# A change to a kernel

A Trainium2 kernel in raw Bass. Each change is traced through the code before it is run; then its result is given, and at the end why.

## The inputs

From the reference program:

~~~python
D_MODEL = 1024
BATCH = 1
SEQ = 256
DEPTH = 1
HEAD_DIM = 64
N_MOBA_HEADS = 6
N_DIFF_HEADS = 6
N_SB_HEADS = 6
DIFF_QK_DIM = HEAD_DIM // 2
MOBA_BLOCK = 256
MOBA_TOPK = 3
MOBA_Q_CHUNK = 64
Q_BLOCK = 128
D_FF = 2816
N_BRANCH = 3
LN_EPS = 1e-5
SUBLN_EPS = 1e-5
MOBA_W = N_MOBA_HEADS * HEAD_DIM
DIFF_QK_W = N_DIFF_HEADS * 2 * DIFF_QK_DIM
DIFF_V_W = N_DIFF_HEADS * HEAD_DIM
SB_W = N_SB_HEADS * HEAD_DIM
IN_SIZES = (MOBA_W, MOBA_W, MOBA_W, DIFF_QK_W, DIFF_QK_W, DIFF_V_W, SB_W, SB_W, SB_W, N_BRANCH * D_MODEL)
N_IN = 3 * MOBA_W + 2 * DIFF_QK_W + DIFF_V_W + 3 * SB_W + N_BRANCH * D_MODEL
F32 = jnp.float32
DEPTH_2 = 2
N_A_LAYERS = DEPTH_2 // 2
N_B_LAYERS = DEPTH_2 - N_A_LAYERS
CONV_WIDTH = 3
N_HEADS = 16
HEAD_DIM_2 = D_MODEL // N_HEADS
N_KV_GROUPS = 4
HEADS_PER_GROUP = N_HEADS // N_KV_GROUPS
CMP_BLOCK = 32
CMP_STRIDE = 16
CMP_HIDDEN = 4 * HEAD_DIM_2
SEL_BLOCK = 64
N_SELECT = 16
WINDOW = 512
N_KV_SLOTS = 6
QUERY_CHUNK = 32
EPS = 1e-6
def setup_inputs(seed=0):
    out = dict(first_inputs(seed))
    for name, value in second_inputs(seed + 1).items():
        if name != "x":
            out[name + "_2"] = value
    return out
def setup_inputs(seed=0):
    import zlib
    import numpy as np
    out = dict(_drawn_inputs(seed))
    spreads = {}
    factors = {'b_gate': 8.0,
     'diff_lambda': 3.325,
     'diff_subln_g': 8.0,
     'ffn_norm_2': 3.505,
     'kv_norm_2': 8.0,
     'cmp_pos_2': 2.876,
     'cmp_b1_2': 41.066,
     'k_norm_2': 8.0,
     'q_norm_2': 8.0}
    for name, (base, spread) in spreads.items():
        noise = np.random.default_rng([zlib.crc32(name.encode()), seed]).standard_normal(out[name].shape)
        drawn = base * np.exp(spread * noise) if base else spread * noise
        out[name] = __import__('jax').numpy.asarray(drawn.astype(out[name].dtype))
    for name, factor in factors.items():
        out[name] = (out[name] * factor).astype(out[name].dtype)
    return out
~~~

## The kernel

This version passes the check below. Parts that the changes do not touch are left out, as marked.

~~~python
from contextlib import ExitStack
import concourse.bass as bass
from concourse import mybir
F32 = mybir.dt.float32
F32R = mybir.dt.float32r
BF16 = mybir.dt.bfloat16
ALU = mybir.AluOpType
ACT = mybir.ActivationFunctionType
AX = mybir.AxisListType
P = 128
D = 1024
KC = D // P
S = 256
NT = S // P
# ... lines 15 to 21 left out
HD = 64
BW = 384
BC = BW // P
# ... lines 25 to 33 left out
GROUPS = 4
PER_GROUP = 4
# ... lines 36 to 45 left out
def two_block_kernel(nc, t, out):
# ... lines 47 to 50 left out
    with ExitStack() as ctx:
        def sb(name, shape, dt=F32):
            return ctx.enter_context(nc.sbuf_tensor(name, shape, dt))
        def sem(name):
            return ctx.enter_context(nc.semaphore(name))
# ... lines 56 to 62 left out
        z_sb = sb("z_sb", [P, NT, D])
# ... lines 64 to 72 left out
        causal = sb("causal", [P, P], BF16)
# ... lines 74 to 76 left out
        ident_b = sb("ident_b", [P, P], BF16)
        cols = sb("cols", [P, 80])
        bank = [ctx.enter_context(nc.psum_tensor(f"bank{i}", [P, 512], F32)) for i in range(8)]
        Y = [[bank[2], bank[3]], [bank[6], bank[7]]]
# ... lines 81 to 99 left out
        k_sel = sb("k_sel", [P, 2, S])
        k_win = sb("k_win", [P, 2, S])
        v_sel = sb("v_sel", [P, NT, S])
        v_win = sb("v_win", [P, NT, S])
# ... lines 104 to 106 left out
        v_cmp = sb("v_cmp", [P, GROUPS, PER_GROUP * HD])
        xc_hi, xc_lo, hid_row, cmp_w2, hid, hid_v, key_sq, key_ms, cmp_bias, kc_sq, kc_ms = layer_memory([
# ... lines 109 to 111 left out
            ("hid_v", [P, 2, GROUPS, PER_GROUP, 32], F32),
# ... lines 113 to 116 left out
        wg, wg_hi, wg_lo, branch_gate, q_ms, qT, sel_p, sel_pT, cmp_p, cmp_pT, cmp_mask, cmp_valid, cmp_row, sel_max, sel_sum, \
            sel_coef, sel_add = layer_memory([
                ("wg", [P, KC, 3 * NQ], F32), ("wg_hi", [P, KC, 3 * NQ], F32R), ("wg_lo", [P, KC, 3 * NQ], F32R),
                ("branch_gate", [P, NT, 3 * NQ], F32), ("q_ms", [P, 2, 2, NQ], F32),
                ("qT", [P, 2, PER_GROUP, S], F32),
# ... lines 122 to 124 left out
                ("sel_max", [P, 2, 8], F32), ("sel_sum", [P, 2, NT, PER_GROUP], F32), ("sel_coef", [P, 2, NT, PER_GROUP], F32),
                ("sel_add", [P, 512], F32)])
        q_n = sel_pT[:].rearrange("p a b c -> p (a b c)")[:, 0:NT * D].rearrange("p (t n c) -> p t n c", t=NT, n=2)
        gate_rows = sel_add[0:3 * NQ, 0:S]
        cmp_l = sel_add[:].rearrange("p (t h n) -> p t h n", t=NT, h=NQ)
# ... lines 130 to 215 left out
        cmp_masked = sem("cmp_masked")
# ... lines 217 to 227 left out
        cmp_exped = sem("cmp_exped")
        cmp_weighted = sem("cmp_weighted")
        cmpT_psum = sem("cmpT_psum")
# ... lines 231 to 236 stand in the diff
        selT_psum = sem("selT_psum")
        selT_act = sem("selT_act")
        selT_dve = sem("selT_dve")
        sel_out = sem("sel_out")
        attended = sem("attended")
# ... lines 242 to 284 left out
        def operand(n):
            return x_sb if n in (0, 1, 2) else z_sb
# ... lines 287 to 298 left out
        def normed_at(n, tt, which=None):
# ... lines 300 to 305 left out
        QKV = {"q, k of moba": ([(0, 256), (256, 256)], 4, 0), "k of moba, q of diff": ([(512, 256), (1152, 256)], 4, 4),
# ... lines 307 to 310 left out
        TILES = [("v of moba, sb",), ("v of diff",), ("q, k of moba",), ("k of moba, q of diff",), ("q, k of diff",),
                 ("gate", MOBA, 0), ("gate", MOBA, 1), ("q, k of sb",), ("branch", MOBA, 0), ("branch", MOBA, 1),
                 ("k, v of sb",), ("gate", DIFF, 0), ("gate", DIFF, 1), ("branch", DIFF, 0), ("branch", DIFF, 1),
                 ("gate", STICK, 0), ("gate", STICK, 1), ("branch", STICK, 0), ("branch", STICK, 1)]
        MIX_SLABS = [(i, kh) for i, what in enumerate(TILES[:16]) for kh in range(1 if what[0] == "branch" else 2)]
# ... lines 316 to 321 left out
        MOBA_GATED = MIX_SLABS.index((TILES.index(("gate", MOBA, 1)), 1))
# ... lines 323 to 337 left out
        def ends(d):
            tile, kh = MIX_SLABS[d]
            return tile if kh == 1 or TILES[tile][0] == "branch" else None
        def branch_slab(b, half):
            return MIX_SLABS.index((TILES.index(("branch", b, half)), 0))
# ... lines 343 to 350 left out
        Q_IN = [[0, 1], [6, 7]]
        Q_T = [[1, 2], [6, 7]]
        SCORES = [[3, 4, 5], [0, 1, 2]]
# ... lines 354 to 359 stand in the diff
            both = t["ffn_w_gate_up_2"][(f - 2) // 2, (f - 2) % 2]
            return both[:, 0:FF], both[:, FF:2 * FF], t["ffn_w_down_2"][(f - 2) // 2, (f - 2) % 2]
        def half_rows(w, kh):
# ... lines 363 to 365 left out
        def width_of(k):
            n = max(m for m in range(len(phases)) if first_slab[m] <= k)
            d = k - first_slab[n]
            narrow = phases[n] == MIXER and d < len(MIX_SLABS) and TILES[MIX_SLABS[d][0]][0] in ("v of diff", "branch")
# ... lines 370 to 372 left out
        def _(sp):
# ... lines 374 to 415 left out
            for n, kind in enumerate(phases):
                s0 = first_slab[n]
                if kind == FFN:
                    gate, up, down = ffn_weights(ffn_number[n])
                    def gate_up(j, kh):
                        def pieces(slot):
                            dst = raw[:, slot, :].rearrange("p (k n) -> p k n", k=4)
                            at = slice(256 * j, 256 * (j + 1))
                            return [(dst[:, :, 0:256], half_rows(gate, kh)[:, :, at]),
# ... lines 425 to 430 left out
                    if n == 0:
                        for at, src in ((CONV_W, t["conv_w_2"][0].rearrange("w (k p) -> (w k) p", p=P)),
                                        (POS, t["cmp_pos_2"].rearrange("a (c q) d -> (a c) (q d)", q=2)),
                                        (CMP_B, t["cmp_b1_2"].rearrange("a (b p) -> (a b) p", p=P))):
                            sp.dma_start(z_sb[at:at + src.shape[0], 0, 0:P], src).then_inc(loaded_rows, 16)
                        for at, src in ((Q_NORM, t["q_norm_2"]), (K_NORM, t["k_norm_2"]), (SUBLN, t["diff_subln_g"])):
                            for twice in range(2):
                                sp.dma_start(z_sb[at:at + src.shape[0], 0, twice * HD:(twice + 1) * HD], src).then_inc(loaded_rows, 16)
                        sp.dma_start(z_sb[:, 1, 0:P], t["diff_lambda"][0].rearrange("a d -> (a d)").partition_broadcast(P)).then_inc(loaded_lam, 16)
# ... lines 440 to 445 left out
                elif kind == MIXER:
                    w = t["w_in"][0]
                    for d, (tile, kh) in enumerate(MIX_SLABS):
# ... lines 449 to 453 left out
                        if what[0] == "gate":
                            c0 = GATE0 + what[1] * D + what[2] * 512
                            load(s0 + d, columns(w, kh, [(c0, 256), (c0 + 256, 256)]))
                        elif what[0] == "branch":
# ... lines 458 to 479 left out
                elif kind == KV:
                    w = t["kv_w_2"]
                    for d, (pair, kh) in enumerate(((1, 0), (1, 1), (2, 0), (0, 0), (0, 1), (2, 1))):
                        load(s0 + d, columns(w, kh, [(512 * pair, 256), (512 * pair + 256, 256)]))
# ... lines 484 to 512 left out
        def _(pool):
# ... lines 514 to 518 left out
            pool.tensor_copy(ident_b[:], ident[:]).then_inc(consts, 1)
# ... lines 520 to 580 left out
        def _(act):
# ... lines 582 to 588 left out
            def split_to(k):
                while highs[0] <= k:
                    split(highs[0])
                    highs[0] += 1
# ... lines 593 to 631 left out
            for n, kind in enumerate(phases):
                s0 = first_slab[n]
                if kind == MIXER:
                    def tile_out(tile):
                        what = TILES[tile]
                        if what[0] in QKV:
                            _, blocks, first = QKV[what[0]]
# ... lines 639 to 787 left out
                if kind == KV:
# ... lines 789 to 795 left out
                    def keys_out(slot, used):
                        v = (v_sel, v_win)[slot]
# ... lines 798 to 833 left out
                if kind == NSA:
                    act.wait_ge(loaded_wg, 16)
                    nc.scalar.activation(wg_hi[:], wg[:], ACT.Copy).then_inc(wg_high, 1)
                    def squares(j, tt):
# ... lines 838 to 841 left out
                        nc.scalar.activation(z_sb[:, tt, 512 * j:512 * (j + 1)], bank[Q_IN[j][tt]][:], ACT.Square).then_inc(q_squared, 1)
# ... lines 843 to 849 left out
                    def exponentials(w):
                        act.wait_ge(sel_neg, w + 1)
                        if w >= 2:
                            act.wait_ge(selT_psum, w - 1)
                            act.wait_ge(sel_weighed, w - 1)
                        for tt in range(NT):
                            for r in range(PER_GROUP):
                                b, at = score_place(tt, r)
                                ins = nc.scalar.activation(sel_p[:, w % 2, b, at], bank[SCORES[w % 2][b]][:, at], ACT.Exp,
                                                           bias=sel_max[:, w % 2, tt * PER_GROUP + r:tt * PER_GROUP + r + 1],
                                                           accum_out=sel_sum[:, w % 2, tt, r:r + 1])
                        ins.then_inc(sel_exped, 1)
                    def transposed_weights(w):
                        act.wait_ge(selT_psum, w + 1)
                        if w >= 2:
                            act.wait_ge(sel_out, w - 1)
                        for b in range(2):
                            ins = nc.scalar.activation(sel_pT[:, w % 2, b, :], bank[SCORES[w % 2][b]][:], ACT.Copy)
                        ins.then_inc(selT_act, 1)
                    exponentials(0)
                    act.wait_ge(gates_out, 1)
# ... lines 871 to 881 stand in the diff
                            .then_inc(cmpT_ready, 1)
# ... lines 883 to 888 stand in the diff
                if kind == FFN:
                    f = ffn_number[n]
                    def hidden(j):
# ... lines 892 to 936 left out
        def _(dve):
# ... lines 938 to 950 left out
            def split_to(k):
                while lows[0] <= k:
                    split(lows[0])
                    lows[0] += 1
            def evacuate_input(index, order=TOKENS_FIRST, first=0):
                for place, (tt, q, src) in enumerate(order, first):
# ... lines 957 to 961 left out
            def add_output(n, tt, factor, y_at):
# ... lines 963 to 965 left out
                for half in range(2):
# ... lines 967 to 971 left out
                    if has_ln(n):
                        ins = nc.vector.scalar_tensor_tensor(out=part, in0=part, scalar=ALPHA / factor, in1=y,
                                                             op0=ALU.mult, op1=ALU.add)
                    else:
                        ins = nc.vector.scalar_tensor_tensor(out=part, in0=y, scalar=factor, in1=part,
                                                             op0=ALU.mult, op1=ALU.add)
# ... lines 978 to 982 left out
            def layer_norm(n, tt, factor):
# ... lines 984 to 988 left out
                nc.vector.tensor_scalar(stats[:, 4 * tt + 2:4 * tt + 3], stats[:, 4 * tt + 1:4 * tt + 2], LN_EPS / factor ** 2, None,
                                        ALU.add).then_inc(spread, 1)
            def layer_norm_apply(n, tt):
# ... lines 992 to 998 left out
                for half, done in enumerate((first_half, normed)):
                    at = slice(half * 512, (half + 1) * 512)
                    nc.vector.scalar_tensor_tensor(out=x_sb[:, tt, at], in0=x_sb[:, tt, at], scalar=rstd, in1=gain[:, 1, at],
                                                   op0=ALU.mult, op1=ALU.add).then_inc(done, 1)
            def rms_norm(n, tt):
                mean = stats[:, 10 + 2 * tt:11 + 2 * tt]
                for half in range(2):
                    dve.wait_ge(squared, 2 * (NT * rms_uses[n] + tt) + half + 1)
                    if half == 0:
                        step(nc.vector.tensor_scalar(mean, stats[:, 8 + tt:9 + tt], 1.0 / D, RMS_EPS, ALU.mult, ALU.add))
                    else:
                        nc.vector.scalar_tensor_tensor(out=mean, in0=stats[:, 14 + tt:15 + tt], scalar=1.0 / D, in1=mean,
                                                       op0=ALU.mult, op1=ALU.add).then_inc(spread, 1)
                dve.wait_ge(rstd_ready, normed_at(n, tt, RMS))
                dve.wait_ge(gain_loaded[2], 16 * (rms_uses[n] + 1))
                for half, done in enumerate((input_half, normed)):
                    at = slice(half * 512, (half + 1) * 512)
                    nc.vector.scalar_tensor_tensor(out=z_sb[:, tt, at], in0=x_sb[:, tt, at], scalar=stats[:, 11 + 2 * tt:12 + 2 * tt],
# ... lines 1017 to 1045 left out
            def small_parameters():
                dve.wait_ge(loaded_lam, 16)
                lf = z_sb[:, 1, 0:P].rearrange("p (a b d) -> p a b d", a=2, b=2)
                dots = z_sb[:, 1, P:P + HD].rearrange("p (a d) -> p a d", a=2)
                step(nc.vector.tensor_tensor(dots, lf[:, :, 0, :], lf[:, :, 1, :], ALU.mult))
                nc.vector.tensor_reduce(lam_col[:, 0:2], dots, AX.X, ALU.add).then_inc(lam_dots, 1)
                dve.wait_ge(lam_exp, 1)
                step(nc.vector.tensor_tensor(lam_col[:, 4:5], lam_col[:, 3:4], lam_col[:, 2:3], ALU.subtract))
                step(nc.vector.tensor_scalar(lam_col[:, 5:6], lam_col[:, 4:5], -LAMBDA_INIT, None, ALU.add))
                step(nc.vector.tensor_scalar(lam_col[:, 6:7], cols[:, SUBLN:SUBLN + 1], 1.0 - LAMBDA_INIT, None, ALU.mult))
            minus_lam, out_gain = lam_col[:, 5:6], lam_col[:, 6:7]
            for n, kind in enumerate(phases):
                s0 = first_slab[n]
                if kind == MIXER:
                    def tile_out(tile):
# ... lines 1061 to 1068 left out
                        elif what[0] == "gate":
# ... lines 1070 to 1075 left out
                            for tt in range(NT):
                                nc.vector.tensor_tensor(gates[:, tt, at], src[tt][:], b_gate[:, b, at], ALU.add).then_inc(gate_sum, 1)
                            dve.wait_ge(gate_sum, 4 * b + 2 * half + 2)
                            nc.vector.engine_nop().then_inc(pair_read[tile % 2], 2)
                        elif what[0] == "branch":
# ... lines 1081 to 1083 left out
                            for tt in range(NT):
# ... lines 1085 to 1088 left out
                                else:
                                    dve.wait_ge(merged, 4 * b)
                                    step(nc.vector.tensor_tensor(gates[:, tt, at], gates[:, tt, at], src[tt][:], ALU.mult))
                                    nc.vector.tensor_tensor(y, y, gates[:, tt, at], ALU.add).then_inc(merged, 1)
# ... lines 1093 to 1144 left out
                    def pair_spread(p):
                        dve.wait_ge(o_sums, p - BC + 1)
                        nc.vector.tensor_scalar(ms_of[p % 2], bank[7][:, S:2 * S], 1.0 / HD, SUBLN_EPS, ALU.mult, ALU.add).then_inc(o_spread, 1)
# ... lines 1148 to 1203 left out
                    tile_out(TILES.index(("branch", STICK, 0)))
                    split_to(s0 + 34)
                    tile_out(TILES.index(("gate", STICK, 1)))
                    evacuate_input(inputs_before(n) + 1, MERGED_FIRST[0:2])
                    tile_out(TILES.index(("branch", STICK, 1)))
# ... lines 1209 to 1211 left out
                if kind == CONV:
                    nc.vector.memset(conv_v[:, :, 0:2], 0.0)
                    split_to(s0 + 7)
                    for j in range(4):
# ... lines 1216 to 1222 left out
                        for k in (2 * j, 2 * j + 1):
# ... lines 1224 to 1226 left out
                            for tap in (1, 0):
                                step(nc.vector.scalar_tensor_tensor(out=a, in0=conv_v[:, k, tap:tap + S], scalar=w[tap],
                                                                    in1=a, op0=ALU.mult, op1=ALU.add))
# ... lines 1230 to 1239 left out
                if kind == KV:
# ... lines 1241 to 1259 left out
                    def keys_spread(slot):
                        dve.wait_ge(key_squared, NT * (slot + 1))
                        ms = key_ms[:, slot, 0, :]
                        step(nc.vector.tensor_reduce(ms, key_sq[:, slot, :, :].rearrange("p t (g d) -> p (t g) d", g=GROUPS), AX.X, ALU.add))
                        nc.vector.tensor_scalar(ms, ms, 1.0 / HD, RMS_EPS, ALU.mult, ALU.add).then_inc(key_spread, 1)
                    def keys_norm(slot):
                        dve.wait_ge(key_rstd, slot + 1)
                        dve.wait_ge(values_ready, NT * (slot + 1))
                        for tt in range(NT):
                            each = key_ms[:, slot, 1, tt * GROUPS:(tt + 1) * GROUPS].unsqueeze(2).to_broadcast([P, GROUPS, HD])
                            src = bank[2 * slot + tt][:, 0:S]
                            ins = nc.vector.tensor_tensor(key_n[:, slot, tt, :].rearrange("p (g d) -> p g d", g=GROUPS),
                                                          src.rearrange("p (g d) -> p g d", g=GROUPS), each, ALU.mult)
# ... lines 1273 to 1291 left out
                    for kv in range(2):
                        split_to(s0 + 11 + kv)
                        dve.wait_ge(hidT_psum, kv + 1)
                        for hb in range(2):
                            c0 = CMP_B + 2 * kv + hb
                            ins = nc.vector.tensor_tensor(cmp_bias[:, kv, hb:hb + 1], hidden_of(kv, hb)[:, GROUPS * 16:GROUPS * 16 + 1],
                                                          cols[:, c0:c0 + 1], ALU.add)
                        ins.then_inc(bias_ready, 1)
                    dve.wait_ge(hid_ready, 4)
                    for hb in range(2):
                        for r in range(PER_GROUP):
# ... lines 1303 to 1306 left out
                    nc.vector.tensor_scalar(kc_ms[:, 1:2], kc_ms[:, 0:1], 1.0 / HD, RMS_EPS, ALU.mult, ALU.add).then_inc(kc_spread, 1)
                    dve.wait_ge(cmp_psum, 2)
                    for r in range(PER_GROUP):
# ... lines 1310 to 1316 left out
                if kind == NSA:
                    dve.wait_ge(wg_high, 1)
                    nc.vector.tensor_tensor(wg_lo[:], wg[:], wg_hi[:].bitcast(F32), ALU.subtract).then_inc(wg_ready, 1)
                    def queries_spread(j, tt):
                        dve.wait_ge(q_squared, NT * j + tt + 1)
                        ms = q_ms[:, j, 0, 8 * tt:8 * (tt + 1)]
                        step(nc.vector.tensor_reduce(ms, z_sb[:, tt, 512 * j:512 * (j + 1)].rearrange("p (h d) -> p h d", h=8), AX.X, ALU.add))
                        nc.vector.tensor_scalar(ms, ms, 1.0 / HD, RMS_EPS, ALU.mult, ALU.add).then_inc(q_spread, 1)
                    def queries_norm(j, tt):
                        dve.wait_ge(q_rstd, NT * j + tt + 1)
                        for gp in range(2):
                            at = 256 * gp
                            each = q_ms[:, j, 1, 8 * tt + 4 * gp:8 * tt + 4 * gp + 4].unsqueeze(2).to_broadcast([P, PER_GROUP, HD])
                            ins = nc.vector.tensor_tensor(q_n[:, tt, j, :].rearrange("p (r g d) -> p r g d", r=PER_GROUP, g=2)[:, :, gp, :],
                                                          bank[Q_IN[j][tt]][:, at:at + 256].rearrange("p (r d) -> p r d", r=PER_GROUP),
                                                          each, ALU.mult)
# ... lines 1333 to 1341 left out
                    queries_spread(1, 0)
                    split_to(s0 + 4)
                    queries_out(0, 0)
# ... lines 1345 to 1351 stand in the diff
                        return x.unsqueeze(3).to_broadcast([P, NT, NQ, 16])
                    def row_maxima(w):
                        dve.wait_ge(sel_scored, w + 1)
                        if w >= 2:
                            dve.wait_ge(sel_exped, w - 1)
                        for b in range(3):
                            heads = 4 if b == 0 else 2
                            to = sel_max[:, w % 2, 0:4] if b == 0 else sel_max[:, w % 2, 2 + 2 * b:4 + 2 * b]
                            ins = nc.vector.tensor_reduce(to, bank[SCORES[w % 2][b]][:].rearrange("p (r m) -> p r m", r=heads), AX.X, ALU.max)
                        step(ins)
                        nc.vector.tensor_scalar(sel_max[:, w % 2, :], sel_max[:, w % 2, :], -1.0, None, ALU.mult).then_inc(sel_neg, 1)
                    def transposed_weights(w):
                        dve.wait_ge(selT_psum, w + 1)
                        if w >= 2:
# ... lines 1366 to 1394 stand in the diff
                    dve.wait_ge(gates_psum, 1)
                    nc.vector.tensor_copy(gate_rows, bank[2][0:3 * NQ, 0:S]).then_inc(gate_rows_out, 1)
                    queries_out(1, 0)
                    dve.wait_ge(gatesT_psum, 1)
# ... lines 1399 to 1405 stand in the diff
                    row_maxima(1)
                    transposed_weights(0)
                    weigh(0)
                    top, total = cmp_row[:, 0, :, :], cmp_row[:, 1, :, :]
                    def masked(j):
                        dve.wait_ge(cmp_scored, j + 1)
                        for gp in range(2):
                            for tt in range(NT):
                                o = cmp_l[:, tt, :, :].rearrange("p (j g r) n -> p j g r n", j=2, g=2)[:, j, gp, :, :]
                                src = bank[6 + j][:, tt * S:(tt + 1) * S].rearrange("p (j r g n) -> p j r g n", j=2, r=PER_GROUP, g=2)[:, j, :, gp, :]
                                mask = cmp_mask[:, tt, :].unsqueeze(1).to_broadcast([P, PER_GROUP, 16])
                                ins = nc.vector.tensor_tensor(o, src, mask, ALU.add)
                        ins.then_inc(cmp_masked, 1)
# ... lines 1419 to 1429 stand in the diff
                    step(nc.vector.tensor_reduce(total, cmp_l, AX.X, ALU.add))
                    step(nc.vector.reciprocal(total, total))
                    dve.wait_ge(branch_gates, 1)
                    gate = branch_gate[:].rearrange("p t (h c) -> p t h c", c=3)[:, :, :, 0]
                    step(nc.vector.tensor_tensor(total, total, gate, ALU.mult))
                    step(nc.vector.tensor_tensor(cmp_l, cmp_l, per_query(cmp_valid), ALU.mult))
                    nc.vector.tensor_tensor(cmp_p[:, :, :, 0:16], cmp_l, per_head(total), ALU.mult).then_inc(cmp_weighted, 1)
                    row_maxima(3)
                    transposed_weights(2)
# ... lines 1439 to 1452 stand in the diff
                        transposed_weights(w)
                        if w == 3:
                            add_unit(1)
# ... lines 1456 to 1461 stand in the diff
                    add_unit(UNITS - 1)
                    evacuate_input(inputs_before(n) + 1, HALVES_FIRST[2:4], 2)
                    boundary(n, 1.0, s0 + 8)
                if kind == FFN:
# ... lines 1466 to 1472 left out
                    def feature_tile(j):
                        done = joined_before[n] + j - token_tiles(n)
                        split_to(s0 + 2 * j + LEAD)
                        for fb in range(4):
                            part, joined = ((silu, gate_joined), (h, up_joined))[fb // 2]
                            dve.wait_ge(low_half, 4 * done + fb + 1)
                            ins = nc.vector.tensor_tensor(part[:, fb % 2, :], FEATURES[j % 2][fb][:, 0:S], part[:, fb % 2, :], ALU.add)
# ... lines 1480 to 1502 left out
                    def keys_out(slot, b):
                        dve.wait_ge(keyT_psum, slot + 1)
                        nc.vector.tensor_scalar((k_sel, k_win)[slot][:].rearrange("p b m -> p (b m)"), bank[b][:],
# ... lines 1506 to 1527 left out
        def _(pe):
            def product(o, x_hi, x_lo, wh, wl, first, last_one, shared=False):
                nc.tensor.matmul(o, x_lo, wh, start=first, stop=False, skip_group_check=shared)
                nc.tensor.matmul(o, x_hi, wl, start=False, stop=False, skip_group_check=shared)
                return nc.tensor.matmul(o, x_hi, wh, start=False, stop=last_one, skip_group_check=shared)
# ... lines 1533 to 1547 left out
            def project(n, s0, slabs, lhs_hi, lhs_lo, ready, second_free=None, behind_first=None):
                def part(d, tiles, known=False, between=None, halves=range(2)):
                    hi, lo = slab_view((s0 + d) % SLOTS, 2, D)
                    each = [(c, slice(tt * P, (tt + 1) * P), slice(half * 512, (half + 1) * 512), Y[tt][half][:])
# ... lines 1552 to 1554 left out
                    for c, toks, at, o in each:
                        nc.tensor.matmul(o, lhs_hi[:, 2 * d + c, toks], hi[:, c, at], start=d == 0 and c == 0, stop=False,
                                         skip_group_check=True)
                    for i, (c, toks, at, o) in enumerate(each):
                        if between and i == len(each) // 2:
                            between()
                        nc.tensor.matmul(o, lhs_lo[:, 2 * d + c, toks], hi[:, c, at], start=False, stop=False, skip_group_check=True)
                    if not known:
                        pe.wait_ge(low_ready, s0 + d + 1)
                    for c, toks, at, o in each:
                        ins = nc.tensor.matmul(o, lhs_hi[:, 2 * d + c, toks], lo[:, c, at], start=False, stop=d == slabs - 1 and c == 1,
                                               skip_group_check=True)
                    return ins
                first = slabs - tail(n)
                for d in range(first):
# ... lines 1570 to 1579 left out
                for tt in range(NT):
                    for d in range(first, slabs):
# ... lines 1582 to 1595 left out
            def feature_slab(k, kh, banks, blocks):
                hi, lo = slab_view(k % SLOTS, 4, 512)
                pe.wait_ge(high_ready, k + 1)
                for c in range(4):
                    for fb in range(blocks):
                        at, o = slice(fb * P, (fb + 1) * P), banks[fb // 2][:, (fb % 2) * S:(fb % 2 + 1) * S]
                        nc.tensor.matmul(o, hi[:, c, at], xT_hi[:, 4 * kh + c, :], start=kh == 0 and c == 0 and fb % 2 == 0, stop=False,
                                         skip_group_check=True)
                        nc.tensor.matmul(o, hi[:, c, at], xT_lo[:, 4 * kh + c, :], start=False, stop=False, skip_group_check=True)
                pe.wait_ge(low_ready, k + 1)
                for c in range(4):
                    for fb in range(blocks):
                        at, o = slice(fb * P, (fb + 1) * P), banks[fb // 2][:, (fb % 2) * S:(fb % 2 + 1) * S]
                        ins = nc.tensor.matmul(o, lo[:, c, at], xT_hi[:, 4 * kh + c, :], start=False, stop=kh == 1 and c == 3,
                                               skip_group_check=True)
# ... lines 1611 to 1618 left out
            def slab_high(k, kh, width, at, dst, shared=False, tiles=range(NT), between=None):
                hi, lo = slab_view(k % SLOTS, 4, width)
                each = [(c, tt, slice(tt * P, (tt + 1) * P)) for c in range(4) for tt in tiles]
                pe.wait_ge(high_ready, k + 1)
                for c, tt, toks in each:
                    nc.tensor.matmul(dst(tt), xT_hi[:, 4 * kh + c, toks], hi[:, c, at], start=kh == 0 and c == 0 and not (shared and tt),
                                     stop=False, skip_group_check=True)
# ... lines 1626 to 1671 left out
            def first_products(tt, chunks, lows):
                toks, (hi, lo) = slice(tt * P, (tt + 1) * P), slab_view(0, 4, 512)
                for x, w in [(xT_hi, lo)] if lows else [(xT_hi, hi), (xT_lo, hi)]:
                    for c in chunks:
                        ins = nc.tensor.matmul(bank[tt][:], x[:, c, toks], w[:, c, :], start=x is xT_hi and not lows and c == 0, stop=False,
                                               skip_group_check=True)
# ... lines 1678 to 1694 left out
            for n, kind in enumerate(phases):
                s0 = first_slab[n]
                if kind == FFN:
# ... lines 1698 to 1790 left out
                    for j in range(1, 3):
# ... lines 1792 to 1798 left out
                        if n == 0 and j == 1:
                            pe.wait_ge(loaded_rows, 16 * 9)
                            nc.tensor.transpose(bank[7][:, 0:ROWS], z_sb[0:ROWS, 0, 0:P], ident[0:ROWS, 0:ROWS]).then_inc(cols_psum, 1)
# ... lines 1802 to 1805 left out
                if kind == MIXER:
                    def slab(d, tokens=range(NT)):
                        tile, kh = MIX_SLABS[d]
                        what, k, banks = TILES[tile], s0 + d, pair_of(tile)
# ... lines 1810 to 1822 left out
                        else:
                            spans, blocks, _ = QKV[what[0]]
# ... lines 1825 to 1836 left out
                    def scores(u):
# ... lines 1838 to 1840 left out
                        for m in range(2 if b == DIFF else 1):
# ... lines 1842 to 1844 left out
                            q, key = qk[rows_at, 2 * BC * b + hd // 2, :], qk[rows_at, 2 * BC * b + BC + hd // 2, :]
# ... lines 1846 to 1856 left out
                    def transpose_weights(u):
                        side = 0 if u // HEADS == DIFF else u % 2
                        pe.wait_ge(prob_ready, u + 1)
                        if u > 0:
                            pe.wait_ge(probT_ready, u)
                        for i in range(3):
                            ins = nc.tensor.transpose(bank[6][:, i * P:(i + 1) * P], prob[:, side, i * P:(i + 1) * P], ident[:])
                        ins.then_inc(probT_psum, 1)
# ... lines 1865 to 1918 left out
                    transpose_input(z_sb, MERGED_FIRST[0:2])
                    slab(ROUND[-1][-1])
                    def second_half():
                        pe.wait_ge(merged, 12)
                        transpose_input(z_sb, MERGED_FIRST[2:4])
# ... lines 1924 to 1982 left out
                if kind == NSA:
# ... lines 1984 to 2017 left out
                    queries_at(1, 0, 1)
                    transpose_queries(0)
                    queries_at(1, 1, 1)
# ... lines 2021 to 2042 stand in the diff
                        for b in range(3):
                            for i in range(4):
                                at = slice(i * P, (i + 1) * P)
# ... lines 2046 to 2052 stand in the diff
                            pe.wait_ge(attended, w - 1)
                        for tt in range(NT):
# ... lines 2055 to 2060 stand in the diff
                        ins.then_inc(sel_out, 1)
                    pe.wait_ge(qT_ready, 2)
                    pe.wait_ge(consts, 2)
                    def compressed_scores(j):
                        pe.wait_ge(qT_ready, 2 * j + 2)
                        for tt in range(NT):
                            for r in range(PER_GROUP):
                                at = tt * S + (j * PER_GROUP + r) * 32
                                ins = nc.tensor.matmul(bank[6 + j][:, at:at + 32], qT[:, j, r, tt * P:(tt + 1) * P], k_cmp[:, j, :], start=True, stop=True)
                        ins.then_inc(cmp_scored, 1)
                    def compressed_out(tt):
                        for g in range(GROUPS):
                            o = bank[CMP_OUT[g // 2]][:, (g % 2) * S:(g % 2 + 1) * S]
# ... lines 2074 to 2078 left out
                    transpose_gates_back()
                    pe.wait_ge(gates_out, 1)
                    scores(1)
                    transpose_weights(0)
# ... lines 2083 to 2091 stand in the diff
                    pe.wait_ge(attended, 1)
                    for tt in range(NT):
                        for g in range(GROUPS):
                            p = cmp_p[:, tt, PER_GROUP * g:PER_GROUP * (g + 1), :].rearrange("p r n -> p (r n)")
                            ins = nc.tensor.transpose(bank[CMP_OUT[tt]][:, g * P:(g + 1) * P], p, ident[:])
# ... lines 2097 to 2116 left out
                    pe.wait_ge(attended, UNITS // 2)
                    transpose_input(z_sb, HALVES_FIRST[0:2])
                    outputs(UNITS - 1)
                    project(n, s0 + 4, KC // 2, xT_hi, xT_lo, lambda d: pe.wait_ge(xT_ready, first_input + (2 if d < 2 else 4)),
                            second_free=lambda: pe.wait_ge(attended, UNITS),
                            behind_first=lambda: transpose_input(z_sb, HALVES_FIRST[2:4]))
# ... lines 2123 to 2141 left out
~~~

## The check

Each version is built for the chip and then run in the instruction-level simulator with its race detector on. The run must end, and the outputs must be finite and agree with the reference within bounds. A version can fail by a data race, a semaphore race, a deadlock, NaN or inf, wrong values, a read of memory that it has not written, or a refusal by the build. The simulator fills memory that was never written with NaN and refuses most reads of bytes that still belong to an earlier tile.

## Change 1, to the kernel above

~~~diff
--- before.py
+++ after.py
@@ -231,6 +231,7 @@
         cmpT_ready = sem("cmpT_ready")
         cmp_out = sem("cmp_out")
         sel_scored = sem("sel_scored")
+        sel_even = sem("sel_even")
         sel_neg = sem("sel_neg")
         sel_exped = sem("sel_exped")
         sel_weighed = sem("sel_weighed")
@@ -354,6 +355,13 @@
         CMP_OUT = [6, 7]
         def score_place(tt, r):
             return (0, slice(r * P, (r + 1) * P)) if tt == 0 else (1 + r // 2, slice((r % 2) * S, (r % 2 + 1) * S))
+        def heads_of(w):
+            pair, rest = w // 4, (w // 2) % 2
+            return [(2 * pair + i // 2, 2 * rest + i % 2) for i in range(PER_GROUP)]
+        def unit_columns(x, w):
+            pair, rest = w // 4, (w // 2) % 2
+            return x[:, :, 512 * pair:512 * (pair + 1)].rearrange("p t (g r n) -> p t g r n", g=2, r=2)[:, :, :, rest, :]
+        SCORE_ORDER = [(0, 0), (1, 2), (0, 1), (1, 3), (0, 2), (1, 0), (0, 3), (1, 1)]
         def ffn_weights(f):
             if f < 2:
                 return t["ffn_w_gate"][0, f], t["ffn_w_up"][0, f], t["ffn_w_down"][0, f]
@@ -871,11 +879,10 @@
                     nc.scalar.activation(branch_gate[:], branch_gate[:], ACT.Exp, scale=-1.0).then_inc(gates_exped, 1)
                     transposed_weights(0)
                     exponentials(1)
-                    split_to(s0 + 7)
+                    transposed_weights(1)
                     exponentials(2)
                     act.wait_ge(cmp_shifted, 1)
                     nc.scalar.activation(cmp_l, cmp_l, ACT.Exp).then_inc(cmp_exped, 1)
-                    transposed_weights(1)
                     for tt in range(NT):
                         act.wait_ge(cmpT_psum, tt + 1)
                         nc.scalar.activation(cmp_pT[:, tt, :, :].rearrange("p g m -> p (g m)"), bank[CMP_OUT[tt]][:], ACT.Copy)\
@@ -883,6 +890,8 @@
                     transposed_weights(2)
                     for w in range(3, UNITS):
                         exponentials(w)
+                        if w == 3:
+                            split_to(s0 + 7)
                         transposed_weights(w)
                     evacuate_input(inputs_before(n) + 1, HALVES_FIRST)
                     boundary(n)
@@ -1345,7 +1354,6 @@
                     queries_out(0, 1)
                     queries_norm(1, 0)
                     queries_spread(1, 1)
-                    split_to(s0 + 5)
                     def per_query(x):
                         return x[:].unsqueeze(2).to_broadcast([P, NT, NQ, 16])
                     def per_head(x):
@@ -1366,29 +1374,31 @@
                             dve.wait_ge(sel_out, w - 1)
                         nc.vector.tensor_copy(sel_pT[:, w % 2, 2, :], bank[SCORES[w % 2][2]][:]).then_inc(selT_dve, 1)
                     def weigh(w):
-                        g, branch = w // 2, 1 + w % 2
+                        pair, rest, branch = w // 4, (w // 2) % 2, 1 + w % 2
                         dve.wait_ge(sel_exped, w + 1)
                         dve.wait_ge(branch_gates, 1)
                         step(nc.vector.reciprocal(sel_sum[:, w % 2, :, :], sel_sum[:, w % 2, :, :]))
-                        gate = branch_gate[:].rearrange("p t (h c) -> p t h c", c=3)[:, :, PER_GROUP * g:PER_GROUP * (g + 1), branch]
-                        nc.vector.tensor_tensor(sel_coef[:, w % 2, :, :], sel_sum[:, w % 2, :, :], gate, ALU.mult).then_inc(sel_weighed, 1)
+                        gate = branch_gate[:].rearrange("p t (q g e r c) -> p t q g e r c", q=2, g=2, e=2, c=3)[:, :, pair, :, rest, :, branch]
+                        nc.vector.tensor_tensor(sel_coef[:, w % 2, :, :].rearrange("p t (g r) -> p t g r", g=2),
+                                                sel_sum[:, w % 2, :, :].rearrange("p t (g r) -> p t g r", g=2), gate, ALU.mult).then_inc(sel_weighed, 1)
                     def add_unit(w):
-                        g = w // 2
                         dve.wait_ge(sel_weighed, w + 1)
                         dve.wait_ge(sel_out, w + 1)
-                        each = sel_coef[:, w % 2, :, :].rearrange("p t r -> p (t r)").unsqueeze(2).to_broadcast([P, NT * PER_GROUP, HD])
+                        z_w = unit_columns(z_sb[:], w)
                         if w == 0:
                             for tt in range(NT):
-                                at = slice(tt * PER_GROUP, (tt + 1) * PER_GROUP)
-                                ins = nc.vector.tensor_tensor(z_sb[:, tt, 0:S].rearrange("p (r d) -> p r d", d=HD),
-                                                              bank[6][:].rearrange("p (r d) -> p r d", d=HD)[:, at, :], each[:, at, :], ALU.mult)
+                                for i in (0, 2):
+                                    at = slice(tt * PER_GROUP + i, tt * PER_GROUP + i + 2)
+                                    each = sel_coef[:, 0, tt, i:i + 2].unsqueeze(2).to_broadcast([P, 2, HD])
+                                    ins = nc.vector.tensor_tensor(z_w[:, tt, i // 2, :].rearrange("p (r d) -> p r d", d=HD),
+                                                                  bank[6][:].rearrange("p (r d) -> p r d", d=HD)[:, at, :], each, ALU.mult)
                             ins.then_inc(attended, 1)
                             dve.wait_ge(attended, 1)
                             return
+                        each = sel_coef[:, w % 2, :, :].rearrange("p t r -> p (t r)").unsqueeze(2).to_broadcast([P, NT * PER_GROUP, HD])
                         step(nc.vector.tensor_tensor(sel_add[:].rearrange("p (r d) -> p r d", d=HD),
                                                      bank[6 + w % 2][:].rearrange("p (r d) -> p r d", d=HD), each, ALU.mult))
-                        zg = z_sb[:, :, 256 * g:256 * (g + 1)]
-                        nc.vector.tensor_tensor(zg, zg, sel_add[:].rearrange("p (t n) -> p t n", t=NT), ALU.add).then_inc(attended, 1)
+                        nc.vector.tensor_tensor(z_w, z_w, sel_add[:].rearrange("p (t g n) -> p t g n", t=NT, g=2), ALU.add).then_inc(attended, 1)
                         dve.wait_ge(attended, w + 1)
                     row_maxima(0)
                     queries_norm(1, 1)
@@ -1399,7 +1409,6 @@
                     gate_of = branch_gate[:].rearrange("p t n -> p (t n)")
                     nc.vector.tensor_copy(gate_of, bank[2][:, S:S + NT * 3 * NQ]).then_inc(gates_out, 1)
                     queries_out(1, 1)
-                    split_to(s0 + 6)
                     dve.wait_ge(gates_exped, 1)
                     step(nc.vector.tensor_scalar(gate_of, gate_of, 1.0, None, ALU.add))
                     nc.vector.reciprocal(gate_of, gate_of).then_inc(branch_gates, 1)
@@ -1419,11 +1428,11 @@
                     dve.wait_ge(cmp_masks, 1)
                     masked(0)
                     row_maxima(2)
+                    transposed_weights(1)
                     masked(1)
                     dve.wait_ge(cmp_masked, 2)
                     step(nc.vector.tensor_reduce(top, cmp_l, AX.X, ALU.max))
                     nc.vector.tensor_tensor(cmp_l, cmp_l, per_head(top), ALU.subtract).then_inc(cmp_shifted, 1)
-                    transposed_weights(1)
                     weigh(1)
                     add_unit(0)
                     dve.wait_ge(cmp_exped, 1)
@@ -1439,14 +1448,15 @@
                     weigh(2)
                     def add_compressed(tt):
                         dve.wait_ge(cmp_out, tt + 1)
-                        nc.vector.tensor_tensor(z_sb[:, tt, 0:S], bank[CMP_OUT[0]][:, 0:S], z_sb[:, tt, 0:S], ALU.add)
-                        nc.vector.tensor_copy(z_sb[:, tt, S:2 * S], bank[CMP_OUT[0]][:, S:2 * S])
+                        first = bank[CMP_OUT[0]][:].rearrange("p (g r n) -> p g r n", g=2, r=2)
+                        z_of = z_sb[:, tt, 0:2 * S].rearrange("p (g r n) -> p g r n", g=2, r=2)
+                        nc.vector.tensor_tensor(z_of[:, :, 0, :], first[:, :, 0, :], z_of[:, :, 0, :], ALU.add)
+                        nc.vector.tensor_copy(z_of[:, :, 1, :], first[:, :, 1, :])
                         nc.vector.tensor_copy(z_sb[:, tt, 2 * S:4 * S], bank[CMP_OUT[1]][:]).then_inc(cmp_added, 1)
                     add_compressed(0)
                     add_compressed(1)
                     dve.wait_ge(cmp_added, NT)
                     row_maxima(4)
-                    split_to(s0 + 7)
                     for w in range(3, UNITS):
                         if w == UNITS - 1:
                             add_unit(w - 1)
@@ -1456,6 +1466,8 @@
                         weigh(w)
                         if w < UNITS - 1:
                             add_unit(w - 1)
+                        if w <= 5:
+                            split_to(s0 + w + 2)
                         if w + 2 < UNITS:
                             row_maxima(w + 2)
                     evacuate_input(inputs_before(n) + 1, HALVES_FIRST[0:2])
@@ -2021,22 +2033,24 @@
                     def query(g, r, tt):
                         return qT[HD * (g % 2):HD * (g % 2 + 1), g // 2, r, tt * P:(tt + 1) * P]
                     def scores(w):
-                        g, keys = w // 2, (k_sel, k_win)[w % 2]
-                        key = keys[HD * (g % 2):HD * (g % 2 + 1), g // 2, :]
+                        keys, heads = (k_sel, k_win)[w % 2], heads_of(w)
                         if w >= 2:
                             pe.wait_ge(selT_act, w - 1)
                             pe.wait_ge(selT_dve, w - 1)
                         banks = [bank[i] for i in SCORES[w % 2]]
                         for b in range(3):
-                            heads = 4 if b == 0 else 2
-                            o = banks[b][:].rearrange("p (r m) -> p r m", r=heads)[:, :, (S - P) * (b > 0):]
-                            nc.tensor.matmul(o, ident_b[:], causal[:].unsqueeze(1).to_broadcast([P, heads, P]), start=True, stop=False,
+                            blocks = 4 if b == 0 else 2
+                            o = banks[b][:].rearrange("p (r m) -> p r m", r=blocks)[:, :, (S - P) * (b > 0):]
+                            nc.tensor.matmul(o, ident_b[:], causal[:].unsqueeze(1).to_broadcast([P, blocks, P]), start=True, stop=False,
                                              skip_group_check=True)
-                        for tt in range(NT):
-                            for r in range(PER_GROUP):
-                                b, at = score_place(tt, r)
-                                ins = nc.tensor.matmul(banks[b][:, at], query(g, r, tt), key[:, 0:P * (tt + 1)], start=False, stop=True,
-                                                       skip_group_check=True)
+                        for tt, i in SCORE_ORDER:
+                            (g, r), (b, at) = heads[i], score_place(tt, i)
+                            key = keys[HD * (g % 2):HD * (g % 2 + 1), g // 2, 0:P * (tt + 1)]
+                            if (tt, i) == (0, 2):
+                                pe.wait_ge(sel_even, w + 1)
+                            ins = nc.tensor.matmul(banks[b][:, at], query(g, r, tt), key, start=False, stop=True, skip_group_check=True)
+                            if (tt, i) == (0, 1):
+                                ins.then_inc(sel_even, 1)
                         ins.then_inc(sel_scored, 1)
                     def transpose_weights(w):
                         pe.wait_ge(sel_exped, w + 1)
@@ -2046,7 +2060,7 @@
                                 ins = nc.tensor.transpose(bank[SCORES[w % 2][b]][:, at], sel_p[:, w % 2, b, at], ident[:])
                         ins.then_inc(selT_psum, 1)
                     def outputs(w):
-                        g, values = w // 2, (v_sel, v_win)[w % 2]
+                        values, heads = (v_sel, v_win)[w % 2], heads_of(w)
                         pe.wait_ge(selT_act, w + 1)
                         pe.wait_ge(selT_dve, w + 1)
                         if w >= 2:
@@ -2055,6 +2069,7 @@
                             for r in range(PER_GROUP):
                                 b, at = score_place(tt, r)
                                 o = bank[6 + w % 2][:, (tt * PER_GROUP + r) * HD:(tt * PER_GROUP + r + 1) * HD]
+                                g = heads[r][0]
                                 for key_tile in range(tt + 1):
                                     p = sel_pT[:, w % 2, b, at.start + key_tile * P:at.start + (key_tile + 1) * P]
                                     ins = nc.tensor.matmul(o, p, values[:, key_tile, g * HD:(g + 1) * HD], start=key_tile == 0, stop=key_tile == tt)
@@ -2083,9 +2098,9 @@
                     pe.wait_ge(qT_ready, 4)
                     compressed_scores(0)
                     scores(2)
+                    transpose_weights(1)
                     compressed_scores(1)
-                    transpose_weights(1)
-                    pe.wait_ge(cmp_masked, 2)
+                    pe.wait_ge(cmp_masked, 1)
                     outputs(0)
                     scores(3)
                     pe.wait_ge(cmp_weighted, 1)
~~~

### Trace

1. The hunks in order:
 - `sel_even`: one new semaphore.
 - Helpers `heads_of`, `unit_columns`, `SCORE_ORDER`.
 - ACT: `transposed_weights(1)` moves ahead of `exponentials(2)`; `split_to(s0 + 7)` moves to w == 3.
 - DVE: `split_to(s0 + 5)`, `(s0 + 6)` and `(s0 + 7)` move into the unit loop.
 - `weigh`/`add_unit`: new gate, `sel_coef` and `z_sb` views.
 - DVE: `transposed_weights(1)` goes between `row_maxima(2)` and `masked(1)`.
 - `add_compressed`: strided views of bank 6 and z.
 - PE: `scores` mixes two groups; `outputs` takes g per head; `transpose_weights(1)` precedes `compressed_scores(1)`; the wait before `outputs(0)` falls from `cmp_masked` 2 to 1.

2. Head mapping. w=0,1 give pair 0, rest 0: heads (0,0),(0,1),(1,0),(1,1). w=2,3 give (0,2),(0,3),(1,2),(1,3). w=5 gives pair 1, rest 0: (2,0),(2,1),(3,0),(3,1). w=7 gives (2,2),(2,3),(3,2),(3,3). With 4 groups of 4, each branch meets each head once.

3. Column mapping. Head 4g+r sits at z column 256g+64r. `unit_columns` takes 512·pair + 256·(g in pair) + 128·rest + n, n<128, which is the same place. `outputs` writes (tt·4+i)·64, so `sel_add` viewed as `(t g n)` has t step 256, g step 128, and heads 2g, 2g+1 in n. These agree. `values[..., g*HD...]` uses `heads[r][0]`, matching the query's group.

4. The gate view splits 48 columns as q2 g2 e2 r2 c3. Head = 8q+4g+2e+r, e = rest. The result is [P,2,2,2], the same shape as both `t g r` views. The Trainium skill's page on DVE operands names tensor_tensor's layout as three 3-D patterns; t, g, r are three free dims, and z_w's t, g, n are also three. They fit.

5. Does `add_unit(0)` use legal shapes? For tt=1, i=2: `at` = 6:8, bank view [P,2,64], `z_w[:,1,1,:]` as [P,2,64], coefficient [P,2,64]. One PSUM input only. All four writes precede the `attended` increment.

6. Row tiles in `scores`. Even g reads partitions 0-63 and odd g 64-127. The PSUM page says two TensorE writes from different row tiles of one tiling mode into one bank × quadrant collide. For w=0, banks [3,4,5], the order is:
 - (0,0) even → bank 3
 - (1,2) odd → bank 5
 - (0,1) even → bank 3, increments `sel_even`
 - (1,3) odd → bank 5
 - wait `sel_even` ≥ 1
 - (0,2) odd → bank 3
 - (1,0) even → bank 4
 - (0,3) odd → bank 3
 - (1,1) even → bank 4
 Only the first bank sees both tiles, and the wait falls between its even and odd writes. The increment rides on the matmul itself, and matmuls complete in program order, so (0,0) is covered too. For w=7 the wait is 8 and eight increments exist. The wait follows its own increment in program order, so there is no self-deadlock.

7. Mask accumulation. Each bank's mask matmul has `start=True` and clears that whole bank. In bank 0 all 512 columns are marked and the scores add. In the other two banks, columns 128:256 of each half are marked, and 0:128 are overwritten. Only one start per bank is issued before any score, so the new order inside a bank changes nothing. The mask contracts 128 rows, thus occupies both halves of the array.

8. Are odd g's queries ready at `scores(0)`? PE waits `qT_ready` 2, and `compressed_scores(0)` reads all 128 partitions of `qT[:,0,r,...]` for both tt under the same value 2. Pair 1 starts at w=4, after the wait for 4. Key bytes of the odd group belong to the same whole-tensor write in `keys_out`.

9. Bank 6: could `outputs(0)` overwrite unread compressed scores? `compressed_scores(0)` fills bank 6 and `masked(0)` reads it, its last instruction making `cmp_masked` 1. `masked(1)` reads bank 7 only. `outputs(0)` writes bank 6, so 1 suffices. The later cmp_p transposes write banks 6 and 7. They wait for `cmp_weighted`, which follows DVE's wait for `cmp_masked` 2, and for `attended` 1, which covers `add_unit(0)`'s read of bank 6.

10. Does the reordering form a cycle? PE: `scores(2)` needs selT 1, which both engines give in `transposed_weights(0)`. `transpose_weights(1)` needs `sel_exped` 2: ACT runs `exponentials(1)` after `sel_neg` 2, and DVE's `row_maxima(1)` precedes everything later. DVE: `masked(0)` needs `cmp_scored` 1, `row_maxima(2)` needs `sel_scored` 3, `transposed_weights(1)` needs `selT_psum` 2; PE issues these in that order. `masked(1)` then needs `cmp_scored` 2, issued next. ACT: `transposed_weights(1)` needs `selT_psum` 2; `exponentials(2)` needs `sel_neg` 3 and `sel_weighed` 1. `scores(3)` needs selT 2 on both, already given. `add_unit(0)` needs `sel_out` 1, from `outputs(0)`. No cycle.

11. `sel_pT` aliases `q_n` in elements 0:2048, which covers the first block of slot 1. ACT's earlier `transposed_weights(1)` still waits `selT_psum` 2. `queries_norm(1, 1)` comes before DVE's transposed copies, and the `qT_ready` 4 wait precedes PE's `transpose_weights(1)`. The query transposes are therefore finished.

12. `add_compressed`. Before it, of the units, only `add_unit(0)` has written z, in rest 0 of pair 0: columns 0:128 and 256:384. The add covers `[:, :, 0, :]`, the same columns; the copy covers rest 1, then 512:1024 is copied. Unit 2 is the first to add into rest 1, and `add_unit(2)` comes at w=3, after the `cmp_added` wait. Units 0-3 fill columns 0:512, so PE's `attended` 4 before the first-half transposes still holds.

13. Splits. DVE reaches s0+5, s0+6, s0+7 at w=3, 4, 5. `project` starts at s0+4 after the units, so its lows exist by then. Could ACT block in `split_to(s0 + 7)` at w=3? `exponentials(3)` is already issued, so DVE's `transposed_weights(3)` can proceed. `add_unit(2)` needs `outputs(2)`, whose selT_act 3 has been given, and then DVE splits s0+5. Trouble would need a raw ring so short that slab s0+7 depends on DVE work behind ACT's stalled copy. The ring depth and PE's loop are left out. The former code had this high split earlier still, so converted slots are free of `project`; the raw-ring dependence stays the one open point.

14. `sel_coef` and `sel_sum` reuse: `exponentials(w)` waits `sel_weighed` w-1, and `weigh(w)` follows `add_unit(w-2)` on DVE, as w=3 shows with `add_unit(1)` ahead of `weigh(3)`. Closed.

15. Weighing. No printed line yields a fault. The riskiest new access is the odd row tile's write into the bank that the even tile has just written, closed by `pe.wait_ge(sel_even, w + 1)`. The residual risk is the delayed low splits against the unseen load ring. The forecast is a pass.

Verdict before the run: it passes the check (chance of passing: 84 in 100).

### Result

The version passed the check. It also gave the right result on a Trainium2 chip.

## Why change 1 passed

A near version deadlocked:

~~~text
DeadlockException: Deadlock detected!
simulate(): machine quiescent with 20 timeline(s) still parked — deadlock:
  core 0 I-1015: parked on SemWait { wait: SyncWait { sync_type: semaphore, id: 224, ant_name: Some("spread"), wait_mode: sem_ge_imm, wait_value: Some(19), wait_reg: None }, receive_overhead_ns: 35 }
  core 0 I-13707: parked on SemWait { wait: SyncWait { sync_type: semaphore, id: 210, ant_name: Some("selT_dve"), wait_mode: sem_ge_imm, wait_value: Some(8), wait_reg: None }, receive_overhead_ns: 12 }
[cut]
~~~

From that version to this one:

~~~diff
--- before.py
+++ after.py
@@ -1467,4 +1467,5 @@
                         if w < UNITS - 1:
                             add_unit(w - 1)
+                        if w <= 5:
                             split_to(s0 + w + 2)
                         if w + 2 < UNITS:
~~~

The moved low splits are the place that could most easily have broken. The change takes DVE's `split_to(s0 + 5)`, `split_to(s0 + 6)` and `split_to(s0 + 7)` out of their old places and runs `split_to(s0 + w + 2)` in the unit loop. The guard `if w <= 5:` stops it at s0+7, reached at w = 5. ACT has by then issued its own `split_to(s0 + 7)`, at w == 3, so DVE asks for no slab beyond that one.

The near version lacks only that guard, so the call stands under `if w < UNITS - 1:`. At w = 6 it calls `split_to(s0 + 8)` before DVE reaches `transposed_weights(7)`, so `selT_dve` stops at 7. The message shows a wait for `selT_dve` 8, which is what `outputs(7)` needs through `pe.wait_ge(selT_dve, w + 1)`. Another instruction waits for `spread` 19, likely fed by the normalization that DVE does only after the units.

DVE's own parked wait is cut from the message and the body of `split` is left out. Likely it waits for slab s0+8 to be loaded or high-split, work that stands behind the end of this phase on the other engines. The rule comes from the code and the message: an in-order engine must not wait, inside the unit loop, for work that itself needs the loop's later units.

The trace in hindsight. Step 13 comes nearest: it lists s0+5, s0+6 and s0+7 at w = 3, 4 and 5 and finds that DVE can go on. It never quotes `if w <= 5:` or asks what w = 6 would do, and step 15 ranks the row-tile write above it. 

The pass settles for this version the doubt in step 13 about the raw ring, whose depth and waits are left out. That step's claim that converted slots are free of `project` also rested on unseen lines. The correct chip result agrees with step 6, where `pe.wait_ge(sel_even, w + 1)` separates the row tiles in the first bank; a version without that wait was not run.

To carry over. When slab splits move into a loop on an in-order engine, work out the slab index for every trip, the last included. Check that no trip waits for a slab whose preparation depends on that engine's later trips.
